# A change to a kernel

A Trainium2 kernel in raw Bass. Each change is traced through the code before it is run; then its result is given, and at the end why.

## The inputs

From the reference program:

~~~python
D_MODEL = 1024
BATCH = 1
SEQ = 256
DEPTH = 2
MEM_LEN = 256
HEAD_DIM = 64
ROPE_THETA = 10000.0
NORM_EPS = 1e-6
BLOCK = 128
SWA_HEADS = 8
SWA_KV_HEADS = 2
SWA_WINDOW = 128
MLA_HEADS = 8
MLA_Q_RANK = 384
MLA_KV_RANK = 256
MLA_NOPE_DIM = 64
MLA_ROPE_DIM = 32
MLA_V_DIM = 64
A_Q = SWA_HEADS * HEAD_DIM
A_KV = SWA_KV_HEADS * HEAD_DIM
EVEN_IN = A_Q + 2 * A_KV + MLA_Q_RANK + MLA_KV_RANK + MLA_ROPE_DIM
EVEN_SPLITS = [A_Q, A_Q + A_KV, A_Q + 2 * A_KV, A_Q + 2 * A_KV + MLA_Q_RANK,
               A_Q + 2 * A_KV + MLA_Q_RANK + MLA_KV_RANK]
EVEN_OUT = SWA_HEADS * HEAD_DIM + MLA_HEADS * MLA_V_DIM
DIL_HEADS = D_MODEL // HEAD_DIM
DIL_PATTERNS = ((128, 1), (512, 4), (2048, 16))
X_HEADS = 4
X_HEAD_DIM = 128
FFN_HIDDEN = -(-8 * D_MODEL // (3 * 256)) * 256
GRID_W = 64
CTX_LEN = 256
EPS = 1e-6
POOL_WINDOWS = (2, 4, 8, 16)
POOL_GROUPS = 4
POOL_GROUP_DIM = D_MODEL // 16
POOL_WIDTH = POOL_GROUPS * POOL_GROUP_DIM
SGU_CHUNK = 128
SGU_HEADS = 4
NA_KH = 8
def setup_inputs(seed=0):
    out = dict(first_inputs(seed))
    for name, value in second_inputs(seed + 1).items():
        if name != "x":
            out[name + "_2"] = value
    return out
def setup_inputs(seed=0):
    import zlib
    import numpy as np
    out = dict(_drawn_inputs(seed))
    spreads = {}
    factors = {'l0_mix_norm': 8.0,
     'l0_sinks': 7.463,
     'l0_q_norm': 8.0,
     'l0_kv_norm': 8.0,
     'l0_x_norm': 8.0,
     'l0_mem_norm': 8.0,
     'l0_ffn_norm': 6.231,
     'l1_mix_norm': 8.0,
     'l1_x_norm': 8.0,
     'l1_mem_norm': 8.0,
     'l1_ffn_norm': 6.571,
     'ctx_2': 21.48,
     'pool_scale_2': 2.708,
     'na_rpb_2': 7.528,
     'c_ctx_2': 8.0}
    for name, (base, spread) in spreads.items():
        noise = np.random.default_rng([zlib.crc32(name.encode()), seed]).standard_normal(out[name].shape)
        drawn = base * np.exp(spread * noise) if base else spread * noise
        out[name] = jnp.asarray(drawn.astype(out[name].dtype))
    for name, factor in factors.items():
        out[name] = (out[name] * factor).astype(out[name].dtype)
    return out
~~~

## The kernel

This version passes the check below. Parts that the changes do not touch are left out, as marked.

~~~python
from contextlib import ExitStack
import numpy as np
import concourse.bass as bass
from concourse import mybir
F32 = mybir.dt.float32
F32R = mybir.dt.float32r
I32 = mybir.dt.int32
ACT = mybir.ActivationFunctionType
ALU = mybir.AluOpType
AX = mybir.AxisListType
P = 128
D = 1024
KD = D // P
S = 256
NB = S // P
NEG = -1.0e30
EPS = 1e-6
SWA_H, MLA_H, DIL_H, X_H, NA_H = 8, 8, 16, 4, 8
FFN1 = 2816
FFN2 = 4096
BANK = 512
# ... lines 22 to 41 left out
        at = base
# ... lines 43 to 47 left out
def constants():
# ... lines 49 to 54 left out
    rot64 = np.zeros((P, P))
# ... lines 56 to 88 left out
    spread = np.zeros((P, 4, P))
# ... lines 90 to 93 left out
def masks():
# ... lines 95 to 97 left out
    swa = np.where((d >= 0) & (d <= 127), 0.0, NEG)
# ... lines 99 to 113 left out
def build(nc, A, out):
    vcol = vec_columns()
    ctx = ExitStack()
    with ctx:
        def sb(name, shape, dt=F32):
            return ctx.enter_context(nc.sbuf_tensor(name, shape, dt))
        def sem(name):
            return ctx.enter_context(nc.semaphore(name))
        XC = sb("resid", [P, KD, 2 * S])
        AT = sb("normed", [P, 2, KD, 2 * S], F32R)
# ... lines 124 to 127 left out
        WK = sb("work", [P, 6400])
        BIAS = sb("bias", [P, NB, NA_H, S])
        MASK = sb("mask", [P, 3 * BANK])
        CST = sb("cst", [P, NCONST])
        ROPE = sb("rope", [P, 4, S])
        SM = sb("scores", [P, 4, BANK])
        RSTD = sb("rstd", [P, 2 * S])
        PT = sb("probs_t", [P, 2, 2, BANK])
        VEC = sb("vec", [P, 256])
# ... lines 137 to 139 left out
        SINK = sb("sink", [P, 2, SWA_H])
        STAT = sb("stat", [P, 6, 8])
        EPSC = sb("eps", [P, 1])
# ... lines 143 to 145 left out
        PST = ctx.enter_context(nc.psum_tensor("pst", [P, BANK], F32))
# ... lines 147 to 151 left out
        SKEW = nc.dram_tensor("skew", [2, 120, 64, 127], F32, kind="Internal").ap()
        def const(name, rows=P):
            lo, hi = CONST_COLS[name]
            return CST[0:rows, lo:hi]
        ident, ones = const("ident"), const("ones")
        def view(t, base, shape, p0=0, p1=P):
            n = 1
            for x in t.shape[1:]:
                n *= x
            dims, step = [], 1
            for k in reversed(shape):
                dims.insert(0, [step, k])
                step *= k
            assert base + step <= n
            return bass.AP(tensor=t[:].tensor, offset=p0 * n + base, ap=[[n, p1 - p0]] + dims)
        TMP = view(PT, 2 * BANK, (2, BANK))
        def wk(base, *shape, **kw):
            return view(WK, base, shape, **kw)
# ... lines 170 to 182 left out
        def merged(T):
            n = 2048 // T
            a = hr(2048, n, T)
            return Pair(Rows(a.high, AT[:, 0], n), Rows(a.low, AT[:, 1], n))
        def hr(base, tiles, T):
            return Pair(view(HR, base, (tiles, T)), view(HR, 4096 + base, (tiles, T)))
        at_pair = Pair(AT[:, 0], AT[:, 1])
        nat = [wk(2048 * i, NB, D) for i in range(3)]
        raw_vec = wk(6144, 2, P)
        memt = view(BIAS, 2048, (KD, S))
        memn = view(BIAS, 0, (KD, S))
        q_t = lambda tiles, T: wk(0, tiles, T)
        k_t = lambda tiles, T: wk(2048, tiles, T)
        swa_k = wk(1024, 2, S)
        va = wk(1536, NB, P)
        kr = wk(1792, 1, S, p0=64, p1=96)
# ... lines 199 to 205 stand in the diff
        v_dil = wk(4096, NB, D)
        v_x = wk(3072, NB, 512)
        v_na = wk(4096, 2 * NB, 512)
        sq1 = wk(4352, KD, S)
        sq_x = view(BIAS, 0, (KD, S))
        sq2 = wk(0, KD, 2 * S)
        sq_ctx, sq_row = wk(0, KD, S), wk(1024, KD, S)
        sq_last = view(SM, 0, (KD, S))
        sq_half = (wk(0, KD, S), sq_last)
        pn = wk(0, 4, S)
        u_t = lambda T: wk(1024, 2, T)
        vs = wk(2048, 4, S)
        pool_a = wk(3072, NB, 4, S)
        po = wk(5120, 2, 2 * S)
        y_t = lambda T: wk(0, KD, T)
        out_nat, out_gain = wk(0, NB, D), wk(2048, D)
        OUT_T = ((PSS[0], PSO), (PSS[1], PST))
        lines = wk(0, 2, 127, p1=120)
# ... lines 224 to 228 left out
        cqn, ckvn = hr(2048, 3, S), hr(2816, 2, S)
# ... lines 230 to 236 left out
        def part(src, base, n, at=0):
# ... lines 238 to 250 left out
        MODS = 8
# ... lines 252 to 347 left out
        pieces, raw_at, landed, after, arrivals = {}, {}, {}, {}, []
# ... lines 349 to 382 left out
        causal, swa, dil = (MASK[:, BANK * i:BANK * (i + 1)] for i in range(3))
        swa_tasks = [two_blocks(halves(q_t(4, S), h, 0, S), swa_k[64 * (h % 2):64 * (h % 2) + 64, h // 4, :],
                                swa, [va[:, b, 64 * (h // 4):64 * (h // 4) + 64] for b in range(NB)],
                                ot.tiles(h // 2, h // 2 + 1), 64, h, sink=h, past=True) for h in range(SWA_H)]
        mla_tasks = [two_blocks(mq[0:96, h, :], mk[0:96, h, :], causal,
# ... lines 388 to 412 left out
        def lots_before(tasks):
            return [sum(t["dst"] is not None for t in tasks[:i]) for i in range(len(tasks) + 1)]
        out_banks, turn_banks = {}, {}
        def out_bank(first, lot):
            return out_banks[first][lot % len(out_banks[first])]
        def prob_slots(tasks):
            wide = [MASK[:, 0:BANK], MASK[:, BANK:2 * BANK]] if tasks[0]["nq"] == 1 else []
            return [SM[:, i, :] for i in range(4)] + wide
        first_in = sem("first_in")
# ... lines 422 to 428 stand in the diff
        w_free = sem("w_free")
        rows_copied = sem("rows_copied")
        cols_full = sem("cols_full")
        cols_free = sem("cols_free")
        acc_full = sem("acc_full")
        acc_free = [sem(f"acc_free{i}") for i in range(4)]
        rope_done = sem("rope_done")
        bias_done = sem("bias_done")
        phase = sem("phase")
        chain = {e: sem("chain_" + e) for e in ("act", "dve", "pool")}
        sq_done = sem("sq_done")
# ... lines 440 to 442 left out
        val_done = sem("val_done")
# ... lines 444 to 479 left out
        def arrive(eng):
            eng.drain().then_inc(phase, 1)
# ... lines 482 to 493 left out
        sin64, cos64, sin_mla, cos_mla = (table(lambda i: ROPE[:, i, :], i) for i in range(4))
        sin_axial, cos_axial = table(const, "sin_axial"), table(const, "cos_axial")
        swa_raw = [q_t(4, S)[:, 2 * i:2 * i + 2, :] for i in range(2)] + [swa_k]
# ... lines 497 to 499 left out
        def chunks(dst, nt, T):
            per = BANK // T
            return [dst.tiles(k, min(k + per, nt)) for k in range(0, nt, per)]
# ... lines 503 to 517 left out
        def _(pe):
# ... lines 519 to 524 left out
            def take(kt, n, base=0):
                s = st["split"]
                assert order[st["unit"]][0]
                st["unit"] += 1
                st["split"] += 1
                pe.wait_ge(w_low, split_pieces[s])
                return view(WH, SLOT * (s % NSPLIT), (SLOT,)), view(WL, SLOT * (s % NSPLIT), (SLOT,))
            def grid(w, kt, n, base=0):
                return [x[:, base:base + kt * n].rearrange("p (k n) -> p k n", k=kt) for x in w]
            def used():
                split_free[st["split"] - 1] = (acc_full, st["acc"])
            def bank():
                g = st["acc"]
                st["acc"] += 1
                if g >= 4:
                    pe.wait_ge(acc_free[g % 4], g // 4)
                return PSACC[g % 4]
            def need(n):
                if n > waited[0]:
                    pe.wait_ge(stored, n)
                    waited[0] = n
            def product(dst, triples):
                n = len(triples)
                for i, ((lh, ll), (rh, rl)) in enumerate(triples):
                    mm(dst, lh, rh, start=i == 0, stop=False)
                    mm(dst, lh, rl, start=False, stop=False)
                    ins = mm(dst, ll, rh, start=False, stop=i == n - 1)
                return ins
            def arriving(groups, ready):
                kt = len(groups[0][0][1])
                for k in range(kt):
                    need(ready(k))
                    for outs in groups:
# ... lines 558 to 562 left out
                        if k == kt - 1:
                            ins.then_inc(acc_full, 1)
# ... lines 565 to 567 left out
            def side_by_side(n, src, kt=KD, ready=None):
                for i in range(n):
                    wh, wl = grid(take(kt, 2 * P), kt, 2 * P)
                    tiles = ([bank(), bank()],) if ready is not None and i == 0 else ([None], [None])
                    for n_group, group in enumerate(tiles):
                        if group[0] is None:
                            group[0] = bank()
                        for k in range(kt):
                            if ready is not None and i == 0:
                                need(ready(k))
                            high = src.high[:, k, 0:S]
                            two = both(high, src.low[:, k, 0:S])
                            for j, b in enumerate(group):
# ... lines 581 to 586 left out
                                else:
                                    mm(b[:, 0:S], wl[:, k, c], high, start=False, stop=False)
                                    ins = mm(out, wh[:, k, c], two, start=False, stop=k == kt - 1)
                                    if k == kt - 1:
                                        ins.then_inc(acc_full, 1)
                    used()
            def groups_of(groups, ready):
                if ready is None:
                    for g in groups:
                        for dst, triples in g(bank()):
                            ins = product(dst, triples)
                        ins.then_inc(acc_full, 1)
                else:
                    arriving([g(bank()) for g in groups], ready)
            def turned(w, cols, src, kt, T, M=P, ready=None):
                wh, wl = w
                def group(m):
                    return lambda b: [
                        (b[0:M, T * j:T * j + T],
                         [((wh[:, k, cols[i]:cols[i] + M], wl[:, k, cols[i]:cols[i] + M]),
                           (src.high[:, k, 0:T], src.low[:, k, 0:T])) for k in range(kt)])
                        for j, i in enumerate(m)]
                groups_of([group(m) for m in banks(len(cols), T)], ready)
# ... lines 610 to 618 left out
            def project(n, src, T=S, ready=None, m=2, kt=KD):
                for i in range(n):
                    turned(grid(take(kt, m * P), kt, m * P), [P * j for j in range(m)], src, kt, T,
                           ready=ready if i == 0 else None)
                    used()
# ... lines 624 to 662 left out
            def mean_square(sq, nt, T):
# ... lines 664 to 670 left out
                ins.then_inc(acc_full, 1)
            def spread(T, at=0, dst=PST, to=None, column=False):
                w, sel = T // 4, const("spread")
                to = at if to is None else to
                st["spread"] += 1
                pe.wait_ge(root_done, st["spread"])
                for j in range(4):
                    ins = mm(dst[:, to + w * j:to + w * j + w], sel[:, P * j:P * j + P], RSTD[:, at:at + w],
                             start=True, stop=True)
                if column:
                    for j in range(4):
                        lo = w * (j % 2)
                        ins = mm(dst[lo:lo + w, T + j // 2:T + j // 2 + 1], RSTD[:, at:at + w], sel[:, P * j:P * j + 1],
                                 start=True, stop=True)
                ins.then_inc(spread_done, 1)
            def copied(g):
                pe.wait_ge(acc_free[g % 4], g // 4 + 1)
            def rotate(raw, rot, name, g):
                copied(g)
                for r in raw:
                    rotated.setdefault(name, []).append(st["acc"])
                    st["rope"] += 1
                    b = bank()
                    p0, n = r.start_partition(), r.shape[0]
                    for j in range(r.shape[1]):
                        ins = mm(b[p0:p0 + n, S * j:S * j + S], rot[p0:p0 + n, p0:p0 + n], r[:, j, :],
                                 start=True, stop=True)
                    ins.then_inc(acc_full, 1)
            def attention(tasks, mods=0, lead=None, tail=None, keys=None, ropes=None, late=None):
# ... lines 700 to 748 left out
                for j in range(pairs + 2):
                    if 0 < j <= pairs:
                        turn(2 * j - 2)
                    if j + 1 < pairs:
# ... lines 753 to 755 left out
                        if j + 1 == late:
                            pe.wait_ge(rope_done, st["rope"])
# ... lines 758 to 776 left out
            def heads_product(stores):
# ... lines 778 to 788 left out
                def rest():
                    part(3, KD).then_inc(acc_full, 1)
# ... lines 791 to 813 left out
            def last_product(src, step):
# ... lines 815 to 832 left out
                ins.then_inc(acc_full, 1)
# ... lines 834 to 840 left out
            def turn_in(src):
                for j in range(4):
# ... lines 843 to 847 left out
                    ins.then_inc(acc_full, 1)
# ... lines 849 to 854 left out
            nc.tensor.transpose(b[:, 128:244], raw_vec[0:116, 1, :], ident[0:116, 0:116]).then_inc(acc_full, 1)
# ... lines 856 to 859 left out
            for l in range(2):
                ready = one_by_one() if l else by_tile(S)
                st["store"] += 4
                if l == 0:
                    project(1, at_pair, ready=ready)
                    pe.wait_ge(mem_in, 16)
                    turn_in(nat[1])
                    project(1, at_pair)
                    mean_square(sq_x, KD, S)
                    project(1, at_pair)
                    spread(S, at=S)
                    pe.wait_ge(ctx_in, 16)
                    turn_in(nat[2])
                    wh, wl = w = grid(take(8, 160), 8, 160)
                    b = bank()
                    for t in range(NB):
                        c = slice(P * t, P * t + P)
                        product(b[:, c], [((AT[:, 0, k, c], AT[:, 1, k, c]), (wh[:, k, 0:P], wl[:, k, 0:P]))
                                          for k in range(KD)])
                    product(b[0:96, S:2 * S], [((wh[:, k, 64:160], wl[:, k, 64:160]),
                                                (AT[:, 0, k, 0:S], AT[:, 1, k, 0:S])) for k in range(KD)])\
                        .then_inc(acc_full, 1)
# ... lines 882 to 903 stand in the diff
                            c = slice(P * t, P * t + P)
                            b = bank()
                            product(b[:].rearrange("p (h d) -> p h d", h=8),
# ... lines 907 to 913 stand in the diff
                        out.append(st["acc"])
                        if i < 8:
                            project(1, at_pair, ready=ready if i == 0 else None)
                        else:
                            values(1)
                        if i == 0:
                            mean_square(sq1, KD, S)
                        elif i == 1:
                            spread(S, column=True)
                        else:
                            rotate(dil_raw[i - 2:i - 1], const("rot64"), "dil", out[i - 2])
                    values(1)
                    attention(dil_tasks, MODS, lead=lambda: values(1), tail=heads_product)
                pe.wait_ge(cols_free, st["pair"])
                side_by_side(3, ot)
                project(1, at_pair.tokens(S, 2 * S))
# ... lines 930 to 953 left out
                        st["store"] += tiles // 2
# ... lines 955 to 965 left out
            for l in range(2):
                T = 2 * S if l == 0 else S
                blocks = list(range(T // P))
                if l == 0:
# ... lines 970 to 981 left out
                    ins.then_inc(acc_full, 1)
# ... lines 983 to 994 left out
                ins.then_inc(acc_full, 1)
# ... lines 996 to 1003 left out
                for s in range(T // S):
# ... lines 1005 to 1010 left out
                    ins.then_inc(acc_full, 1)
                if l:
                    spread(S, at=S)
                for s in range(T // S):
# ... lines 1015 to 1019 left out
                    ins.then_inc(acc_full, 1)
                pe.wait_ge(ln_done, 4 if l == 0 else 6)
                for s in range(T // S):
# ... lines 1023 to 1031 left out
                    ins.then_inc(acc_full, 1)
# ... lines 1033 to 1047 left out
                attention(na_tasks(l), 0 if l else MODS, lead=lambda: values(1, blocks=[0, 1, 2, 3]), tail=gate_tail,
                          keys=st["acc"] - 3, ropes=st["rope"] - 1)
# ... lines 1050 to 1091 left out
                        st["store"] += tiles * T // BANK
# ... lines 1093 to 1116 left out
        def _(pool):
# ... lines 1118 to 1121 left out
            def skew():
# ... lines 1123 to 1129 left out
                for i in range(16):
                    pool.wait_ge(w_low, split_pieces[ffn_split[0] + 2 * i - 1])
                    l, j = i // 8, i % 8
                    src = bass.AP(tensor=WK[:].tensor, offset=127 * l, ap=[[6400, 120], [0, 8], [1, 127]])
                    pool.dma_start(SKEW[l][:, 8 * j:8 * j + 8, :], src).then_inc(skew_w, 16)
            def rope(raw, cosv, name):
                for g, r in zip(rotated[name], raw):
                    pool.wait_ge(acc_full, g + 1)
                    nc.gpsimd.tensor_tensor(r, r, cosv(r), ALU.mult).then_inc(rot_done, 1)
                    st["rot"] += 1
                    pool.wait_ge(rot_done, st["rot"])
            def attention(tasks, lead=None):
                slots, first = prob_slots(tasks), st["task"]
                for n, t in enumerate(tasks):
                    if n == 2 and lead is not None:
                        lead()
                    pool.wait_ge(inv_done, first + n + 1)
                    p = slots[n % len(slots)][:, 0:t["first"]]
                    nc.gpsimd.tensor_scalar(p, p, STAT[:, n % len(slots), 6:7], None, ALU.mult).then_inc(p_done, 1)
                st["task"] += len(tasks)
            def bias(l):
                if l == 0:
                    pool.wait_ge(skew_w, 16 * 18)
                for r in range(4):
                    for i in range(4):
                        src = bass.AP(tensor=SKEW.tensor, offset=(l * 120 + i + 7 - r) * 64 * 127 + 63,
                                      ap=[[126, 64], [15 * 64 * 127, NA_H], [1, 64]])
                        dst = BIAS[64 * (r % 2):64 * (r % 2) + 64, r // 2, :, 64 * i:64 * i + 64]
                        pool.dma_start(dst, src).then_inc(bias_in, 16)
                pool.wait_ge(bias_in, 16 * 16 * (l + 1))
                win = const("window")
                for i in range(NB * NA_H):
# ... lines 1162 to 1167 stand in the diff
            skew()
            rope(dil_raw, cos64, "dil")
            attention(dil_tasks)
            st["task"] += X_H
            pool.wait_ge(o_full, st["task"])
            for l in range(2):
                if l:
                    pool.wait_ge(max_done, st["task"])
                nc.gpsimd.memset(wpool, 0.0).then_inc(pad_zero, 1)
                bias(l)
                rope(na_raw(2 * S if l == 0 else S), cos_axial, f"na{l}")
                attention(na_tasks(l))
        @block.scalar
        def _(act):
            st = {"phase": 0, "chain": 0, "acc": 0, "task": 0, "sig": 0, "split": 0, "store": 0, "res": [], "lot": 0,
                  "pair": 0, "roots": 0}
            go = lambda: fence(act, st)
            for done, src, dst in (
# ... lines 1186 to 1190 left out
                act.dma_start(dst, src).then_inc(done, 16)
            def bank():
                g = st["acc"]
                st["acc"] += 1
                act.wait_ge(acc_full, g + 1)
                return PSACC[g % 4], acc_free[g % 4]
            def split(n=1):
                for _ in range(n):
                    s = st["split"]
                    if s >= len(split_ids):
                        return
                    st["split"] += 1
                    u = split_ids[s]
                    if s >= NSPLIT:
                        act.wait_ge(*split_free[s - NSPLIT])
                    for n, (w0, nw, _) in enumerate(pieces[u]):
                        act.wait_ge(w_full[landed[u, n][0]], landed[u, n][1])
                        r = raw_at[u, n]
                        nc.scalar.activation(WH[:, s % NSPLIT, w0:w0 + nw], RAW[:, r:r + nw], ACT.Copy)\
                            .then_inc(w_high, 1)
            def copy_out(dst, src=lambda b: b[:, 0:BANK], scale=1.0):
                b, free = bank()
                nc.scalar.activation(dst, src(b), ACT.Copy, scale=scale).then_inc(free, 1)
# ... lines 1214 to 1216 left out
            def squares(src, sq, nt, T, res=False):
                nc.scalar.activation(SCRATCH[:, st["roots"] % 11:st["roots"] % 11 + 1], EPSC[:], ACT.Sqrt)
                st["roots"] += 1
                for k in range(nt):
                    if res:
                        g = st["res"][k * len(st["res"]) // nt]
                        act.wait_ge(acc_free[g % 4], g // 4 + 1)
                    nc.scalar.activation(sq[:, k, 0:T], src[:, k, 0:T], ACT.Square).then_inc(sq_done, 1)
            def residual_squares(units, sq, T, gain=None):
# ... lines 1226 to 1228 left out
                for u in range(units):
                    if u < units - 1:
                        split()
                    for i in range(n * u // units, n * (u + 1) // units):
                        g = st["acc"] + i
                        act.wait_ge(acc_free[g % 4], g // 4 + 1)
                        for k in range(KD * i // n, KD * (i + 1) // n):
                            nc.scalar.activation(sq[:, k, 0:T], XC[:, k, 0:T], ACT.Square,
                                                 scale=1.0 if gain is None else gain[:, k:k + 1]).then_inc(sq_done, 1)
# ... lines 1238 to 1242 left out
            def gained_highs(units, gain, n=4):
                nc.scalar.activation(SCRATCH[:, st["roots"] % 11:st["roots"] % 11 + 1], EPSC[:], ACT.Sqrt)
                st["roots"] += 1
                for u in range(units):
                    if u < units - 1:
                        split()
                    for i in range(n * u // units, n * (u + 1) // units):
# ... lines 1250 to 1252 left out
                        for k in tiles:
                            st["store"] += 1
                            nc.scalar.activation(at_pair.high[:, k, 0:S], XC[:, k, 0:S], ACT.Copy,
                                                 scale=VEC[:, gain + k:gain + k + 1]).then_inc(high_done, 1)
# ... lines 1257 to 1259 left out
            def root(nt, T, at=0, bias=EPSC):
                b, free = bank()
                w = T // 4
                nc.scalar.activation(RSTD[:, at:at + w], b[:, 0:w], ACT.Sqrt, scale=1.0 / (nt * P),
                                     bias=bias[:]).then_inc(free, 1)
            def tmp_like(i, d):
                return view(PT, BANK * (2 + i % 2), tuple(d.shape[1:]))
            def highs(dsts, ready=None):
                for d in dsts:
                    i = st["store"]
                    st["store"] += 1
                    if ready is None:
                        st["val"] = st.get("val", 0) + 1
                        act.wait_ge(val_done, st["val"])
                    else:
                        act.wait_ge(*ready)
                    nc.scalar.activation(d.high, tmp_like(i, d.high), ACT.Copy).then_inc(high_done, 1)
            def shifted_highs(l, which, T, dsts=None, s0=0, k=0):
                for d in norm_chunks(T) if dsts is None else dsts:
# ... lines 1279 to 1281 left out
                    act.wait_ge(val_done, st["val"])
# ... lines 1283 to 1290 left out
            def shape(n):
                return lambda b: b[:, 0:BANK].rearrange("p (a n) -> p a n", a=n)
            shape2 = shape(2)
            def attention(tasks, mods=0, lead=None):
# ... lines 1295 to 1339 left out
            def merged_high(T, k):
                st["store"] += 1
                st["val"] += 1
                act.wait_ge(val_done, st["val"])
                nc.scalar.activation(merged(T).high[:, k, 0:T], y_t(T)[:, k, :], ACT.Copy).then_inc(high_done, 1)
# ... lines 1345 to 1358 left out
            nc.scalar.activation(VEC[:, 128:244], b[:, 128:244], ACT.Copy).then_inc(free, 1)
# ... lines 1360 to 1364 left out
            for l in range(2):
                if l == 0:
# ... lines 1367 to 1370 left out
                    copy_out(swa_raw[1], shape2, 64 ** -0.5)
                    split()
                    root(KD, S, at=S)
                    f = vcol["final_norm"]
                    nc.scalar.activation(ROOTED, VEC[:, f:f + KD], ACT.Square).then_inc(gain_done, 1)
                    nc.scalar.activation(EPS2, EPSC[:], ACT.Square).then_inc(gain_done, 1)
                    act.wait_ge(gain_done, 2)
                    nc.scalar.activation(ROOTED, ROOTED, ACT.Sqrt, bias=EPSC[:]).then_inc(gain_done, 1)
                    copy_out(swa_raw[2], shape2)
                    split()
                    turned_in(XC[:, :, S:2 * S])
                    highs(mem_chunks()[0:2])
                    b, free = bank()
                    nc.scalar.activation(va, b[:, 0:S].rearrange("p (a n) -> p a n", a=2), ACT.Copy)
                    nc.scalar.activation(kr[:, 0, :], b[64:96, S:2 * S], ACT.Copy).then_inc(free, 1)
                    split()
                    highs(mem_chunks()[2:4])
# ... lines 1388 to 1411 stand in the diff
                    def mla_lead():
                        for i in range(4):
                            copy_out(mk[0:64, 2 * i:2 * i + 2, :], lambda b: shape2(b)[0:64])
                        st["acc"] += 5
                        for i in range(NB):
                            copy_out(mv[:, i, :])
                        split()
                    attention(swa_tasks + mla_tasks, MODS, lead=mla_lead)
                else:
# ... lines 1421 to 1423 left out
                    root(KD, S)
                    split(3)
                    for i in range(4):
                        highs(mem_chunks()[i:i + 1])
# ... lines 1428 to 1662 left out
        def _(dve):
# ... lines 1664 to 1667 left out
            pending = []
            BIG = 3.0e38
            def link(ins):
                st["chain"] += 1
                ins.then_inc(chain["dve"], 1)
                dve.wait_ge(chain["dve"], st["chain"])
            def bank():
                g = st["acc"]
                st["acc"] += 1
                dve.wait_ge(acc_full, g + 1)
                return PSACC[g % 4], acc_free[g % 4]
            def own(free):
                dve.wait_ge(free, (st["acc"] - 1) // 4 + 1)
            def split(n=1):
                for _ in range(n):
                    s = st["split"]
                    if s >= len(split_ids):
                        return
                    st["split"] += 1
                    u = split_ids[s]
                    done = split_pieces[s] - len(pieces[u])
                    for n, (w0, nw, _) in enumerate(pieces[u]):
                        dve.wait_ge(w_high, done + n + 1)
                        r, c = raw_at[u, n], slice(w0, w0 + nw)
                        V.tensor_tensor(WL[:, s % NSPLIT, c], RAW[:, r:r + nw], WH[:, s % NSPLIT, c].bitcast(F32),
                                        ALU.subtract).then_inc(w_low, 1)
                        raw_free[u, n] = (w_low, done + n + 1)
            def tmp_like(i, d):
                return view(PT, BANK * (2 + i % 2), tuple(d.shape[1:]))
            def low():
                i, d, shifts = pending.pop(0)
                dve.wait_ge(high_done, i + 1)
                t, high = tmp_like(i, d.low), d.high.bitcast(F32)
# ... lines 1701 to 1707 left out
            def room():
                while len(pending) > 1:
                    low()
                i = st["store"]
                st["store"] += 1
                if i >= 2:
                    dve.wait_ge(stored, i - 1)
                return i
            def flush():
                while pending:
                    low()
# ... lines 1719 to 1724 left out
            def spreaded():
                st["spread"] += 1
                dve.wait_ge(spread_done, st["spread"])
            def rstd(T, at=0):
                inverted(T, at)
                spreaded()
            def norm(src, dsts, T, gain, at=0, halfway=None, lead=None):
                rstd(T, at)
                k = 0
                for n, d in enumerate(dsts):
                    if lead is not None and n == 2:
                        lead()
                    if halfway is not None and 2 * n == len(dsts) + 1:
                        flush()
                        halfway()
                    i = room()
                    t = tmp_like(i, d.high)
                    for j in range(d.high.shape[1]):
                        ins = V.scalar_tensor_tensor(t[:, j, :], src[:, k, 0:T], VEC[:, gain + k:gain + k + 1],
                                                     PST[:, at:at + T], ALU.mult, ALU.mult)
                        k += 1
# ... lines 1746 to 1751 stand in the diff
                    if gain is None:
                        ins = V.tensor_tensor(dst[:, k, :], src[:, k, 0:S], PST[:, at:at + S], ALU.mult)
                    else:
                        ins = V.scalar_tensor_tensor(dst[:, k, :], src[:, k, 0:S], VEC[:, gain + k:gain + k + 1],
                                                     PST[:, at:at + S], ALU.mult, ALU.mult)
                link(ins)
            def mod_gain(l, which):
                gcol = vcol[f"norm{which + 1}_g_2"] + 8 * l
                m = 48 * l + 24 * which + 8
                for s in range(2):
                    link(V.scalar_tensor_tensor(MGAIN[:, which, :, s], MODC[:, m:m + 8, s], 1.0,
                                                VEC[:, gcol:gcol + 8], ALU.add, ALU.mult))
            def mod_tiles(l, which, dsts, T, s0=0, k=0, hold=False):
                for d in dsts:
                    i = room()
                    t = tmp_like(i, d.high)
                    parts = [(k + j, j, s) for j in range(d.high.shape[1]) for s in range(T // S)]
# ... lines 1769 to 1772 left out
                    ins.then_inc(val_done, 1)
# ... lines 1774 to 1793 left out
            def times_row(dst, g, scale=1.0):
                dve.wait_ge(acc_full, g + 1)
                V.scalar_tensor_tensor(dst, PSACC[g % 4][:].rearrange("p (a n) -> p a n", a=2), scale, RROW2, ALU.mult,
                                       ALU.mult).then_inc(acc_free[g % 4], 1)
            def memory(l, lo=0, hi=4):
                gain = vcol[f"l{l}_mem_norm"]
                for n, d in list(enumerate(mem_chunks()))[lo:hi]:
# ... lines 1801 to 1805 left out
                    ins.then_inc(val_done, 1)
# ... lines 1807 to 1827 left out
            def turned(ins):
                st["turned"] += 1
                ins.then_inc(rope_done, 1)
                dve.wait_ge(rope_done, st["turned"])
            def key_turned():
                b, free = bank()
                V.tensor_tensor(kr_turned[:, 0, :], b[64:96, 0:S], sin_mla(kr)[:, 0, :], ALU.mult).then_inc(free, 1)
# ... lines 1835 to 1840 left out
            def rope(raw, sinv):
                dve.wait_ge(stored, st["store"])
                for i, r in enumerate(raw):
                    b, free = bank()
                    p0, n = r.start_partition(), r.shape[0]
                    m = r.shape[1]
                    rot = b[p0:p0 + n, 0:S * m].rearrange("p (a n) -> p a n", a=m)
                    tmp = TMP[p0:p0 + n, 0, 0:S * m].rearrange("p (a n) -> p a n", a=m)
                    V.tensor_tensor(tmp, rot, sinv(r), ALU.mult).then_inc(free, 1)
                    st["rot"] += 1
                    dve.wait_ge(rot_done, st["rot"])
                    own(free)
                    turned(V.tensor_tensor(r, r, tmp, ALU.add))
            def final_tiles(u):
# ... lines 1855 to 1857 left out
                for t in (1, 0):
# ... lines 1859 to 1861 left out
                    V.tensor_tensor(out_nat[:, t, c], OUT_T[t][u // 2][:, S * (u % 2):S * (u % 2) + S], out_gain[:, c],
                                    ALU.mult).then_inc(fin_y, 1)
# ... lines 1864 to 1899 left out
            def attention(tasks, mods=0, lead=None, both=False, between=()):
# ... lines 1901 to 1908 left out
                def maxima(j):
# ... lines 1910 to 1913 left out
                    if tasks[a]["nq"] == 1:
                        for n in (a, a + 1):
                            st["chain"] += 1
                            fold(n, 0, BIG, 2).then_inc(chain["dve"], 1)
                        for n in (a, a + 1):
                            dve.wait_ge(chain["dve"], st["chain"] - a - 1 + n)
                            fold(n, 1, STAT[:, n % len(slots), 2:3], 0).then_inc(max_done, 1)
                    else:
                        for n in (a, a + 1):
                            h = tasks[n]["sink"]
                            low = BIG if h is None else SINK[:, 1, h:h + 1]
                            fold(n, 0, low, 0)
                            fold(n, 1, low, 1).then_inc(max_done, 1)
                def inverse(n):
# ... lines 1928 to 1935 left out
                    if both:
                        p = slots[n % len(slots)][:, 0:S]
                        V.tensor_scalar(p, p, stat[:, 6:7], None, ALU.mult).then_inc(p_done, 1)
                    p, c = slots[n % len(slots)][:, S:2 * S], 5 + t["nq"]
                    V.tensor_scalar(p, p, stat[:, c:c + 1], None, ALU.mult).then_inc(p_done_dve, 1)
                def output(n):
                    d = tasks[n]["dst"]
                    if d is not None:
                        dve.wait_ge(high_done, st["store"] + 1)
                        st["store"] += 1
                        V.tensor_tensor(d.low[:, 0, :], out_bank(first, lots[n])[:, 0:S],
                                        d.high[:, 0, :].bitcast(F32), ALU.subtract).then_inc(stored, 1)
# ... lines 1948 to 1976 left out
            def angle(i):
                if i == 0:
                    dve.wait_ge(const_in, 32)
                    link(V.tensor_copy(posf, SM[:, 2, 0:S].bitcast(I32)))
                f = const("freq64" if i < 2 else "freq_mla")
                ang = ROPE[:, i, :]
                quarter = 0.25 if i % 2 else 0.0
                link(V.tensor_scalar(ang, posf, f, None, ALU.mult))
                link(V.tensor_scalar(turns, ang, float(1 / (2 * np.pi)), quarter, ALU.mult, ALU.add))
                link(V.tensor_scalar(turns, turns, MAGIC, None, ALU.add))
                link(V.tensor_scalar(turns, turns, MAGIC, None, ALU.subtract))
                for c in (C1, C2, C3):
                    link(V.scalar_tensor_tensor(ang, turns, -c, ang, ALU.mult, ALU.add))
                if i % 2:
                    link(V.tensor_scalar(ang, ang, float(np.pi / 2), None, ALU.add))
                link(V.tensor_scalar(ang, ang, 3.1415925, -3.1415925, ALU.min, ALU.max))
                if i == 3:
                    V.tensor_copy(STAT[:, 0, 0:1], ROPE[:, 0, 0:1]).then_inc(angles, 1)
            st["acc"] += 1
            for k in range(KD):
                g = st["acc"] + k // 2
                dve.wait_ge(acc_free[g % 4], g // 4 + 1)
                V.tensor_tensor(sq_x[:, k, :], XC[:, k, 0:S], XC[:, k, 0:S], ALU.mult).then_inc(sq_done, 1)
            st["acc"] += 4
            for l in range(2):
                if l == 0:
                    norm(XC, norm_chunks(S), S, vcol["l0_mix_norm"], lead=split)
                    split()
                    angle(0)
                    split()
                    angle(1)
                    split()
                    st["acc"] += 6
# ... lines 2010 to 2028 stand in the diff
                              between=(key_turned, key_spread))
                    st["acc"] += 2
                else:
                    g = st["acc"]
                    st["acc"] += 1
                    split()
                    inverted(S)
                    split()
                    rooted_row(column=True)
# ... lines 2038 to 2062 left out
                gain = vcol[f"l{l}_ffn_norm"]
# ... lines 2064 to 2071 left out
                for kind, c in ffn_turns:
                    tiles = FFN_CHUNKS[c][1]
                    if kind == "in":
                        for m in range(0, tiles, 2):
# ... lines 2076 to 2090 left out
                            V.tensor_tensor(TMP[:, i % 2, :].rearrange("p (a n) -> p a n", a=2), gate,
                                            b[:].rearrange("p (a n) -> p a n", a=2), ALU.mult).then_inc(free, 1)
# ... lines 2093 to 2122 left out
            for l in range(2):
# ... lines 2124 to 2142 left out
                for b in range(nb):
                    V.tensor_scalar(vs[:, b, :], vs[:, b, :], BN[:, b, 6:7], BN[:, b, 8:9], ALU.subtract,
                                    ALU.mult).then_inc(ln_done, 1)
# ... lines 2146 to 2159 left out
                for s in range(T // S):
# ... lines 2161 to 2164 left out
                    V.tensor_scalar(t[:, 1, :], b[:, S:2 * S], VEC[:, ps + 1:ps + 2], None, ALU.mult).then_inc(free, 1)
# ... lines 2166 to 2169 left out
                for s in range(T // S):
# ... lines 2171 to 2173 left out
                    V.tensor_tensor(TMP[:, i % 2, :].rearrange("p (a n) -> p a n", a=2),
                                    b[:, 0:BANK].rearrange("p (a n) -> p a n", a=2),
                                    u_t(T)[:, :, c], ALU.mult).then_inc(free, 1)
# ... lines 2177 to 2190 left out
                for b3 in range(3):
                    for m in range(KD):
# ... lines 2193 to 2204 left out
                        V.tensor_tensor(tmp if b3 else y, SM[:, i % 2, 0:T], b[:, 0:T], ALU.mult).then_inc(free, 1)
                        if b3:
                            own(free)
                            ins = V.tensor_tensor(y, y, tmp, ALU.add)
                            if b3 == 2:
                                ins.then_inc(val_done, 1)
# ... lines 2211 to 2229 left out
                for kind, c in ffn2_turns(T):
# ... lines 2231 to 2233 left out
                    if kind == "in":
                        for m in range(0, tiles, 2):
# ... lines 2236 to 2238 left out
                            if l:
# ... lines 2240 to 2249 left out
                                V.scalar_tensor_tensor(TMP[:, i % 2, :], s, 0.0, s, ALU.max, ALU.mult)\
                                    .then_inc(val_done, 1)
# ... lines 2252 to 2308 left out
            for j in range(2):
# ... lines 2310 to 2312 left out
                V.tensor_scalar(y, y, RCOL[:, 0:1], None, ALU.mult).then_inc(fin_half, 1)
            assert st["split"] == len(split_ids)
        @block.sync
        def _(sp):
# ... lines 2317 to 2328 left out
            for at, i in enumerate(landing):
# ... lines 2330 to 2338 left out
                for n, (_, words, parts) in enumerate(pieces[i]):
# ... lines 2340 to 2346 left out
                    for width, col, src in parts:
                        piece = RAW[:, r:r + words].rearrange("p (k n) -> p k n", n=width)
                        sp.dma_start(piece[:, :, col:col + src.shape[2]], src).then_inc(full, 16)
# ... lines 2350 to 2378 left out
~~~

## The check

Each version is built for the chip and then run in the instruction-level simulator with its race detector on. The run must end, and the outputs must be finite and agree with the reference within bounds. A version can fail by a data race, a semaphore race, a deadlock, NaN or inf, wrong values, a read of memory that it has not written, or a refusal by the build. The simulator fills memory that was never written with NaN and refuses most reads of bytes that still belong to an earlier tile.

## Change 1, to the kernel above

~~~diff
--- before.py
+++ after.py
@@ -199,7 +199,7 @@
         kr_turned = wk(3328, 1, S, p0=64, p1=96)
         cq = wk(2048, 3, S)
         ckv = wk(2816, 2, S)
-        sq_cq, sq_ckv = wk(3328, 3, S), wk(4096, 2, S)
+        sq_cq, sq_ckv = wk(3328, 3, S), view(BIAS, 2048, (2, S))
         mv = wk(2048, NB, 512)
         mq = wk(4352, MLA_H, S)
         mk = view(BIAS, 2048, (MLA_H, S))
@@ -422,7 +422,7 @@
         const_in = sem("const_in")
         x_in, mem_in, ctx_in = sem("x_in"), sem("mem_in"), sem("ctx_in")
         masks_in = sem("masks_in")
-        angles = sem("angles")
+        angles, sin_done = sem("angles"), sem("sin_done")
         w_full = [sem(f"w_full{i}") for i in range(NFULL)]
         w_high = sem("w_high_done")
         w_low = sem("w_low_done")
@@ -882,22 +882,33 @@
                     used()
                     project(1, at_pair)
                     project(1, at_pair, m=1)
-                    project(1, at_pair)
                     mean_square(sq_cq, 3, S)
+                    w, b = grid(take(KD, 256), KD, 256), bank()
+                    for m in range(2):
+                        c = slice(P * m, P * m + P)
+                        ins = product(b[:, S * m:S * m + S],
+                                      [((w[0][:, k, c], w[1][:, k, c]),
+                                        (at_pair.high[:, k, 0:S], at_pair.low[:, k, 0:S])) for k in range(KD)])
+                        if m == 0:
+                            spread(S)
+                    ins.then_inc(acc_full, 1)
+                    used()
+                    pe.wait_ge(const_in, 32)
+                    rotate(swa_raw, const("rot64"), "swa", st["acc"] - 3)
+                    st["store"] += 2
+                    need(st["store"])
+                    w = grid(take(3, 576), 3, 576)
+                    turned(w, [96 * h for h in range(4)], cqn, 3, S, M=96)
                     mean_square(sq_ckv, 2, S)
-                    spread(S)
-                    pe.wait_ge(const_in, 32)
-                    rotate(swa_raw, const("rot64"), "swa", st["acc"] - 1)
+                    turned(w, [96 * h for h in range(4, 6)], cqn, 3, S, M=96)
+                    used()
                     spread(S, at=S)
-                    st["store"] += 3
-                    need(st["store"])
-                    turned(grid(take(3, 576), 3, 576), [96 * h for h in range(6)], cqn, 3, S, M=96)
-                    used()
                     turned(grid(take(3, 192), 3, 192), [0, 96], cqn, 3, S, M=96)
                     used()
                     heads = lambda x, k: x[:, k, :].rearrange("p (h d) -> p h d", h=8)[:, :, 64:128]
                     def mla_lead():
                         wh, wl = w = grid(take(2, 1024), 2, 1024)
+                        need(st["store"])
                         turned(w, [P * h for h in range(8)], ckvn, 2, S)
                         rotate(mla_raw, const("rot_mla"), "mla", st["acc"] - 5)
                         for t in range(NB):
@@ -907,7 +918,9 @@
                                     [((ckvn.high[:, k, c], ckvn.low[:, k, c]), (heads(wh, k), heads(wl, k)))
                                      for k in range(2)]).then_inc(acc_full, 1)
                         used()
-                    attention(swa_tasks + mla_tasks, MODS, lead=mla_lead, tail=heads_product, late=SWA_H // 2)
+                    st["store"] += 1
+                    attention(swa_tasks + mla_tasks, MODS, lead=mla_lead, tail=heads_product, late=SWA_H // 2,
+                              keys=st["acc"] - 3)
                 else:
                     out = []
                     for i in range(10):
@@ -1162,6 +1175,7 @@
                     pool.wait_ge(w_low, split_pieces[bias_split[l] + i])
                     row = BIAS[:, i // NA_H, i % NA_H, :]
                     nc.gpsimd.tensor_tensor(row, row, win, ALU.add).then_inc(bias_done, 1)
+            pool.wait_ge(sin_done, 1)
             rope(swa_raw, cos64, "swa")
             attention(swa_tasks + mla_tasks, lead=lambda: rope(mla_raw, cos_mla, "mla"))
             st["task"] += X_H
@@ -1388,24 +1402,26 @@
                     copy_out(cq[:, 0:2, :], shape2)
                     split()
                     copy_out(cq[:, 2, :], lambda b: b[:, 0:S])
-                    split()
-                    copy_out(ckv, shape2)
-                    split()
+                    st["res"] = [st["acc"] - 2, st["acc"] - 1]
+                    squares(cq, sq_cq, 3, S, res=True)
+                    root(3, S)
                     c = vcol["c_2"]
                     nc.scalar.activation(SILC[:, :, 0:2].rearrange("p k s -> p s k"),
                                          VEC[:, c:c + 16].rearrange("p (s k) -> p s k", s=2), ACT.Silu)
                     act.wait_ge(angles, 1)
-                    nc.scalar.activation(ROPE[:], ROPE[:], ACT.Sin)
-                    act.drain().then_inc(chain["act"], 1)
-                    act.wait_ge(chain["act"], 1)
-                    squares(cq, sq_cq, 3, S)
-                    squares(ckv, sq_ckv, 2, S)
-                    root(3, S)
+                    nc.scalar.activation(ROPE[:], ROPE[:], ACT.Sin).then_inc(sin_done, 1)
+                    split()
+                    highs(chunks(cqn, 3, S))
+                    copy_out(ckv, shape2)
+                    st["res"] = [st["acc"] - 1]
+                    squares(ckv, sq_ckv, 2, S, res=True)
+                    split()
+                    st["acc"] += 3
+                    for i in range(2):
+                        copy_out(mq[0:96, 2 * i:2 * i + 2, :], lambda b: shape2(b)[0:96], 96 ** -0.5)
                     root(2, S, at=S)
-                    st["acc"] += 3
-                    highs(chunks(cqn, 3, S) + chunks(ckvn, 2, S))
-                    for i in range(3):
-                        copy_out(mq[0:96, 2 * i:2 * i + 2, :], lambda b: shape2(b)[0:96], 96 ** -0.5)
+                    copy_out(mq[0:96, 4:6, :], lambda b: shape2(b)[0:96], 96 ** -0.5)
+                    highs(chunks(ckvn, 2, S))
                     split()
                     copy_out(mq[0:96, 6:8, :], lambda b: shape2(b)[0:96], 96 ** -0.5)
                     split()
@@ -1746,6 +1762,17 @@
                     ins.then_inc(val_done, 1)
                     pending.append((i, d, None))
                 flush()
+            def gain_tiles(src, dsts, T, gain, at=0):
+                k = 0
+                for d in dsts:
+                    i = room()
+                    t = tmp_like(i, d.high)
+                    for j in range(d.high.shape[1]):
+                        ins = V.scalar_tensor_tensor(t[:, j, :], src[:, k, 0:T], VEC[:, gain + k:gain + k + 1],
+                                                     PST[:, at:at + T], ALU.mult, ALU.mult)
+                        k += 1
+                    ins.then_inc(val_done, 1)
+                    pending.append((i, d, None))
             def plain_norm(src, dst, gain=None, at=0):
                 rstd(S, at)
                 for k in range(KD):
@@ -2010,19 +2037,28 @@
                     plain_norm(memt, memn, at=S)
                     split()
                     memory(0, 0, 2)
+                    angle(2)
+                    angle(3)
                     split()
                     memory(0, 2, 4)
-                    angle(2)
-                    split()
-                    angle(3)
-                    split(2)
-                    st["acc"] += 9
+                    split()
                     dve.wait_ge(masks_in, 32)
                     V.tensor_scalar(SINK[:, 1, :], SINK[:, 0, :], -1.0, None, ALU.mult)
-                    norm(cq, chunks(cqn, 3, S), S, vcol["l0_q_norm"])
-                    norm(ckv, chunks(ckvn, 2, S), S, vcol["l0_kv_norm"], at=S)
-                    rope(swa_raw, sin64)
                     st["acc"] += 8
+                    rstd(S)
+                    gain_tiles(cq, chunks(cqn, 3, S), S, vcol["l0_q_norm"])
+                    split()
+                    flush()
+                    st["acc"] += 1
+                    dve.wait_ge(sin_done, 1)
+                    rope(swa_raw[0:1], sin64)
+                    split()
+                    rope(swa_raw[1:3], sin64)
+                    st["acc"] += 2
+                    rstd(S, S)
+                    gain_tiles(ckv, chunks(ckvn, 2, S), S, vcol["l0_kv_norm"], at=S)
+                    flush()
+                    st["acc"] += 2 + 4
                     split()
                     attention(swa_tasks + mla_tasks, MODS,
                               lead=lambda: rope(mla_raw[0:4], sin_mla),
~~~

### Trace

1. The diff, hunk by hunk.
 - `sq_ckv` goes from WK words 4096..4608 to BIAS words 2048..2560.
 - A semaphore `sin_done` is new.
 - PE: `mean_square(sq_cq)` comes before the ckv product, `spread(S)` sits inside that product, the rotation follows, and `mean_square(sq_ckv)` falls between two mq groups. `need` is split 2 + 1, with the last wait in `mla_lead`, and `keys=st["acc"] - 3` is passed.
 - Pool: waits `sin_done` before `rope(swa_raw...)`.
 - ACT: squares, roots, Sin, highs and mq copies are reordered; the drain on `chain["act"]` goes.
 - DVE: `gain_tiles` is new; angles move earlier; `norm` becomes `rstd` plus `gain_tiles`; ropes are split in two.

2. Bounds and overlap of `sq_ckv`. BIAS has 2·8·256 = 4096 words, so 2560 fits. Words 2048..4096 are also `memt` and `mk`. Could DVE still be reading `memt`? `plain_norm(memt, memn, at=S)` ends in `link(ins)`, and `memory` follows it. ACT reaches `squares(ckv...)` only after `highs(chunks(cqn...))`, which waits `val_done` from a later DVE tile. Does `mk` land over squares that PE still reads? `root(2, S, at=S)` waits the acc_full of the mean square, and the `mk` copies come later on ACT. Both directions are held.

3. PE bank numbers. Vector transposes take group 0, x 1..4, mean square 5, project 6, memory turn 7..10, project 11, mean square 12, project 13, ctx turn 14..17, va/kr 18. New order: cq[0:2] 19, cq[2] 20, cq mean square 21, ckv 22, rotations 23..25, mq 26 and 27, ckv mean square 28, mq 29 and 30, then `mla_lead` from 31. This takes one bank per mean square, as its `then_inc(acc_full, 1)` and ACT's `root` taking one bank indicate.

4. ACT counts: copies 19 and 20, root 21, copy 22, `st["acc"] += 3` over 23..25, mq 26 and 27, root 28, mq 29, mq 30. All match. `st["res"]` is [19, 20], so k = 0, 1, 2 select 19, 19, 20, the copies that wrote those tiles. For ckv it is [22], correct for both tiles. Later setters of `st["res"]` are left out.

5. DVE counts. After the first 1 + 4 the counter is 5. The old code adds 6, 9 and then ropes at 24; that adds up only if `inverted` (left out) takes one group per call: 5, then 6 + 6 = 12, then 13 + 9 = 22, 23, ropes 24..26. That equals the old PE order. New: 13 + 8 = 21, `rstd(S)` takes 21; +1 skips 22; ropes take 23, 24, 25; +2 gives 28, `rstd(S, S)` takes 28; +2 + 4 gives 35. The `mla_lead` rotation starts after four key banks 31..34, hence at 35. Everything agrees.

6. Does `spread(S)` inside the ckv product form a cycle? It waits `root_done` from DVE, which needs ACT's root of 21, which needs PE's mean square, issued earlier. ACT before that root waits only copies 19 and 20. DVE before it must finish `split` for unit 6. DVE splits units 0..3 in the first norm and angles, 4 after `plain_norm`, 5 and 6 around `memory(0, 2, 4)`, 7 after the cq tiles, 8 between ropes, 9 last. The new and old totals are six each in the changed region, and ACT's totals are five each.

7. Later waits around the ropes. Group 27 needs 23 freed, 28 needs 24, 29 needs 25, all by DVE ropes. Those ropes need `stored` (the flush, so ACT's cqn highs), `sin_done`, and `rot_done` from Pool. ACT issues Sin, split, cqn highs before ckv, without waiting on 27. DVE's split of unit 8 comes between ropes; with ACT two slots ahead its high part follows the ckv copy, which needs only group 22. `split_free` for ckv is acc_full 23, met by group 22. The size of NSPLIT and RAW, and the landing order, are left out; nothing printed closes a cycle.

8. Sin ordering. `ACT.Sin` waits `angles`, raised at the end of `angle(3)`, whose steps are linked. DVE raises it after `memory(0, 0, 2)`, whose highs ACT did earlier. Pool and DVE now each have `wait_ge(sin_done, 1)` before the first rope. The counter rises once. Where `turns` and `posf` lie is left out.

9. Store and temporary buffers. `chunks(cqn, 3, S)` gives two tiles, ckvn one; ACT and DVE take them in that order. TMP is the same memory as the two `tmp_like` slots: could `rope` overwrite a tile that ACT reads? `flush()` waits `high_done`, and `rope` waits `stored`. Could the ckv tile overwrite rope's `tmp` early? `turned` waits `rope_done` after the read. Both close.

10. PST. Its lower half is read by the cq tiles; `spread(S, at=S)` writes the same bank. The Trainium skill's PSUM page makes the bank, not the address, the thing to guard. That spread waits the next `root_done`, which DVE raises after the flush whose lows needed highs of those tiles. The first spread likewise follows the linked `plain_norm`. In the ckv bank, the second half's `start=True` clears bits of a finished first half, and by the same page data stays.

11. Removed joint waits. `rotate(swa_raw, ..., st["acc"] - 3)` has acc 23, so it waits the copy of 20, after all swa copies on ACT. `keys` is 31 − 3 = 28, so mq copies 29 and 30 are not covered there; does MLA read them early? `mla_lead` calls `rotate(mla_raw, ..., st["acc"] - 5)` with acc 35, so `copied(30)`. ckvn is covered by `need(st["store"])`, with `st["store"] += 1` before `attention`. Whether `attention` raises that counter before calling the lead is left out.

12. WK overlap: `sq_cq` 3328..4096 meets `kr_turned`, written in `between`, after root 21. `mq` at 4352 no longer meets any squares. nat[2] was read by groups 14..17, whose copies precede.

13. Weighing: no printed line gives a fault; bank, split, spread and store counts all balance. The riskiest new access is `sq_ckv` over `memt` and `mk`, closed by `link(ins)` with `val_done` and by the wait in `root(2, S, at=S)`. The remaining doubt is the left-out slot counts and the counter in PE `attention`. The forecast is a pass.

Verdict before the run: it passes the check (chance of passing: 74 in 100).

### Result

The version passed the check. It also gave the right result on a Trainium2 chip.

## Why change 1 passed

A near version failed with a data race:

~~~text
RaceCondition: Single-core race (core 0)
READ(work) without proper synchronization with prior op WRITE(work) which is Activation instruction #60, but this READ is only synchronized with Activation instructions through #57.
Prior Instruction I-14666 : ACT Activation wait:S[acc_full]>=20 out=[dt.float32@work_set+2048:[[6400, 128], [1, 512]]] in=[dt.float32@acc3_set:[[512, 128], [1, 512]], 0, 1, 0] func=ActivationFunctionType.Copy  update:S[acc_free3]++1
Current Instruction I-14675 : ACT Activation out=[dt.float32@work_set+3328:[[6400, 128], [1, 256]]] in=[dt.float32@work_set+2048:[[6400, 128], [1, 256]], 0, 1, 0] func=ActivationFunctionType.Square  update:S[sq_done]++1
~~~

From that version to this one:

~~~diff
--- before.py
+++ after.py
@@ -200,5 +200,5 @@
         cq = wk(2048, 3, S)
         ckv = wk(2816, 2, S)
-        sq_cq, sq_ckv = wk(3328, 3, S), wk(4096, 2, S)
+        sq_cq, sq_ckv = wk(3328, 3, S), view(BIAS, 2048, (2, S))
         mv = wk(2048, NB, 512)
         mq = wk(4352, MLA_H, S)
@@ -1403,5 +1403,6 @@
                     split()
                     copy_out(cq[:, 2, :], lambda b: b[:, 0:S])
-                    squares(cq, sq_cq, 3, S)
+                    st["res"] = [st["acc"] - 2, st["acc"] - 1]
+                    squares(cq, sq_cq, 3, S, res=True)
                     root(3, S)
                     c = vcol["c_2"]
@@ -1413,5 +1414,6 @@
                     highs(chunks(cqn, 3, S))
                     copy_out(ckv, shape2)
-                    squares(ckv, sq_ckv, 2, S)
+                    st["res"] = [st["acc"] - 1]
+                    squares(ckv, sq_ckv, 2, S, res=True)
                     split()
                     st["acc"] += 3
~~~

The riskiest place is ACT reading `cq` straight after copying it. The old order had `act.drain().then_inc(chain["act"], 1)` and a wait before `squares(cq, sq_cq, 3, S)`; the change removes both. The replacement is `st["res"] = [st["acc"] - 2, st["acc"] - 1]` with `res=True`, so each square first waits `acc_free[g % 4]`, raised by the copy itself. For groups 19, 19, 20 these waits are `acc_free[3]` at 5 twice, then `acc_free[0]` at 6.

The near version lacks these waits. Its message names the pair: the copy I-14666 (acc_full>=20, acc3, so group 19) writes work+2048, and Square I-14675 reads those words, synchronized only through #57 while the copy is #60. The rule, from the message: ACT's issue order does not order a read behind an earlier ACT write; a wait or an explicit drain must.

The ckv squares get the same wait on group 22. The move of `sq_ckv` likely prevents a further race, not run alone: at words 4096 to 4608 it would overlap `mq` from 4352, whose copies of groups 26 and 27 ACT issues before `root(2, S, at=S)` waits for the ckv mean square. In BIAS, `mk` is copied after that root.

The trace in hindsight. Step 4 decided it, recounting the waits to 19, 19, 20 and 22, though without saying that they replace the removed drain. Step 8 credits that drain solely to ROPE readers; it also covered `cq` and `ckv`.

Step 6 is false: "ACT before that root waits only copies 19 and 20"; a `split()` between the copies also waits `w_full` and possibly `split_free`, and the squares wait `acc_free`. Step 12 is false: "no longer meets any squares"; `sq1` also starts at 4352.

Step 7's "with ACT two slots ahead" is a guess, and steps 3, 5, 7, 8 and 11 lean partly on left-out lines. The pass settles the doubts over slot counts and the store counter for the simulator; the chip run gave right results.

To carry over. When a change removes a drain and wait on ScalarE, list every later ACT read of an earlier ACT write that it covered, and find the semaphore wait or explicit drain that now orders each. Also recheck scratch overlaps when copies move ahead of the wait that ended the scratch's use.
